# Two-layer modulated transformer with differential and latent attention and expert routing

A Trainium2 kernel in raw Bass, and a series of changes to it. Each change is traced through the code, then its result is given.

The kernel keeps the residual x in SBUF and streams weights unit by unit through the RAW = 11 slots of raw, loaded by the sync queue. ACT rounds each split unit into w_hi, DVE subtracts to get w_lo, and PE sums three products per tile into PSUM banks. Each layer normalises x, runs both attentions, adds the gated projection into x with gated_add, and then runs the dense FFN (layer 0) or the routed experts (layer 1). The engines run in parallel, and counting semaphores such as unit_done, lo_ready, acc_dve and ffn_added order them. Within DVE, link and mark count instructions on dve_step, and link also waits for the count.

## The inputs

The reference program's inputs, by name, type and shape:

~~~text
x: float32 [1, 256, 1024]
c: float32 [1, 1024]
positions: int32 [1, 256]
w_ada: float32 [2, 1024, 6144]
b_ada: float32 [2, 6144]
g_attn: float32 [2, 1024]
w_in: float32 [2, 1024, 2208]
diff_lambda: float32 [2, 4, 64]
diff_subln_g: float32 [2, 128]
rel_bias: float32 [32, 4]
mla_q_norm: float32 [2, 384]
w_uq: float32 [2, 384, 768]
mla_kv_norm: float32 [2, 256]
w_ukv: float32 [2, 256, 1024]
w_o: float32 [2, 1024, 1024]
g_ffn: float32 [2, 1024]
ffn_w1: float32 [1, 1024, 2816]
ffn_w3: float32 [1, 1024, 2816]
ffn_w2: float32 [1, 2816, 1024]
moe_router: float32 [1, 1024, 8]
moe_w1: float32 [1, 8, 1024, 2816]
moe_w3: float32 [1, 8, 1024, 2816]
moe_w2: float32 [1, 8, 2816, 1024]
g_final: float32 [1024]
~~~

## The kernel

This version passes the check below. Parts that the changes do not touch are left out, as marked.

~~~python
import math
from contextlib import ExitStack
import concourse.bass as bass
from concourse import mybir
F32 = mybir.dt.float32
F32R = mybir.dt.float32r
I32 = mybir.dt.int32
U32 = mybir.dt.uint32
ALU = mybir.AluOpType
ACT = mybir.ActivationFunctionType
AX = mybir.AxisListType
P = 128
D = 1024
SEQ = 256
TILES = SEQ // P
KC = D // P
DEPTH = 2
DIFF_HEADS = 4
MLA_HEADS = 8
QK = 64
ROPE = 32
HALF = ROPE // 2
MD = QK + ROPE
Q_RANK = 384
KV_RANK = 256
MKV = KV_RANK + ROPE
BUCKETS = 32
D_FF = 2816
FB = 256
BLOCKS = D_FF // FB
EXPERTS = 8
SLOTS = P
MAX_OVER = (2 * SEQ) // (SLOTS + 1)
MAX_PASS = EXPERTS + MAX_OVER
EPS = 1e-6
MASKED = -1e30
NB = 512
UNIT = 2048
RAW = 11
HIS = 3
THETA = 10000.0
LAM_INIT = [0.8 - 0.6 * math.exp(-0.3 * l) for l in range(DEPTH)]
THRESHOLDS = list(range(1, 17)) + [math.ceil(16 * 8 ** ((b - 16) / 16) - 1e-9) for b in range(17, BUCKETS)]
IN_GROUPS = [("mq", 1536, Q_RANK), ("mkv", 1920, MKV), ("dq", 0, 512), ("dk", 512, 512), ("dv", 1024, 512)]
def static_units():
    units = []
    def ada(l, g):
        units.extend((("ada", l, g, kh), UNIT, False) for kh in range(2))
# ... lines 49 to 69 left out
def ffn_order():
    out = []
    for j in range(BLOCKS):
        out += [("A", j), ("B", j)] + ([("C", j - 1)] if j else [])
    return out + [("C", BLOCKS - 1)]
CONSTS = {}
# ... lines 76 to 79 left out
N_CONST = _at
COLS = {}
# ... lines 82 to 86 left out
N_COLS = _at
def build(nc, x_in, pos_in, pos_cols, consts_in, cols_in, b_ada, rel_bias, diff_lambda, g_final, w_static, w_moe, out):
    UN = static_units()
    N_STATIC = len(UN)
    unit_of = {name: n for n, (name, _, _) in enumerate(UN)}
    offset, at = [], 0
    for _, cols, _ in UN:
        offset.append(at)
        at += P * cols
    split_units = [n for n, u in enumerate(UN) if u[2]]
    split_of = {UN[n][0]: h for h, n in enumerate(split_units)}
    N_SPLIT = len(split_units)
    FFN = ffn_order()
    UPP = len(FFN)
    ffn_index = {name: r for r, name in enumerate(FFN)}
    assert UPP % RAW == 0 and UPP % HIS == 0
    with ExitStack() as ctx:
        top = [(nc.sbuf_base + 63) // 64 * 64]
        def at_offset(name, shape, dt, offset):
            return nc.alloc_sbuf_tensor_at(name, shape, dt, offset=offset).ap()
        def size(shape):
            n = 4
            for s in shape[1:]:
                n *= s
            return (n + 31) // 32 * 32
        def sb(name, shape, dt=F32):
            t = at_offset(name, shape, dt, top[0])
            top[0] += size(shape)
            return t
# ... lines 116 to 120 left out
        TH = sb("TH", [P, KC, SEQ], F32R)
        TL = sb("TL", [P, KC, SEQ], F32R)
# ... lines 123 to 219 left out
        bank = [ctx.enter_context(nc.psum_tensor(f"bank{i}", [P, NB], F32)) for i in range(8)]
        bank = [b[:] for b in bank]
        ADA = bank[7]
        def const(name):
            return consts[:, CONSTS[name][0]:CONSTS[name][1]]
        def col(name):
            return cols[:, COLS[name][0]:COLS[name][1]]
# ... lines 227 to 232 left out
        def sem(name):
            return ctx.enter_context(nc.semaphore(name))
# ... lines 235 to 283 left out
        NS = len(steps)
        def n_keys(s):
            return P * (steps[s][2] + 1)
        def wait(eng, s, value):
            if not isinstance(value, int) or value > 0:
                eng.wait_ge(s, value)
        class Unit:
            def __init__(self, name, p=None):
# ... lines 292 to 301 left out
                else:
# ... lines 303 to 309 left out
                    self.hi_free = p * UPP + (n + 1 - HIS)
        def act_hi(eng, u):
            eng.wait_ge(raw_loaded[u.slot], u.loaded)
            wait(eng, unit_done, u.hi_free)
            nc.scalar.activation(w_hi[:, u.hi_slot, 0:u.cols], raw[:, u.slot, 0:u.cols], ACT.Copy).then_inc(hi_ready, 1)
        def dve_lo(eng, u):
            eng.wait_ge(hi_ready, u.ready)
            nc.vector.tensor_tensor(w_lo[:, u.slot, 0:u.cols], raw[:, u.slot, 0:u.cols],
                                    w_hi[:, u.hi_slot, 0:u.cols].bitcast(F32), ALU.subtract).then_inc(lo_ready, 1)
        def split_unit(h):
            return Unit(UN[split_units[h]][0])
        def acc_last(group):
            kind, l, *n = group
            return Unit({"in": ("in", l, *n, 1), "uq": ("uq", l, *n), "v": ("ukv", l), "wo": ("wo", l, *n, 1)}[kind])
        H_WO = [split_of[("wo", l, 0, 0)] for l in range(DEPTH)]
        block = ctx.enter_context(nc.Block())
        @block.sync
        def _(sp):
            sp.dma_start(x[:], x_in.rearrange("o (t p) n -> p (o t) n", p=P)).then_inc(x_loaded, 16)
            for n, (name, c, _) in enumerate(UN):
                if name == ("A", 3):
                    sp.wait_ge(acc_dve, 2)
                    sp.dma_start(gate_a[:], b_ada[1:2, 2 * D:3 * D].broadcast_to([P, D])).then_inc(gate_a_row, 16)
                if name == ("wo", 1, 0, 0):
                    sp.wait_ge(ffn_added, 1)
                    sp.dma_start(gate_f[:], b_ada[1:2, 5 * D:6 * D].broadcast_to([P, D])).then_inc(gate_f_row, 16)
                wait(sp, unit_done, n - RAW + 1)
                sp.dma_start(raw[:, n % RAW, 0:c],
                             w_static[offset[n]:offset[n] + P * c].rearrange("(p c) -> p c", p=P)).then_inc(raw_loaded[n % RAW], 16)
            def expert_units(p, expert):
                for r in range(UPP):
                    n = N_STATIC + r
                    sp.wait_ge(unit_done, p * UPP + (n - RAW + 1))
                    sp.dma_start(raw[:, n % RAW, :], w_moe[bass.ds(expert, 1), r].rearrange("e p c -> p (e c)"))\
                        .then_inc(raw_loaded[n % RAW], 16)
            expert_units(0, 0)
            sp.wait_ge(tables, 1)
            n_pass = sp.value_load(pass_i[0:1, MAX_PASS + 1:MAX_PASS + 2], min_val=EXPERTS, max_val=MAX_PASS)
            with sp.Fori(1, n_pass) as p:
                expert = sp.value_load(pass_i[0:1, bass.ds(p, 1)], min_val=0, max_val=EXPERTS - 1)
                expert_units(p, expert)
            sp.wait_ge(acc_dve, 4)
            sp.dma_start(gate_a[:], g_final.unsqueeze(0).broadcast_to([P, D])).then_inc(gate_a_row, 16)
            for t in range(TILES):
                sp.wait_ge(final_ready, t + 1)
                sp.dma_start(out[0, t * P:(t + 1) * P, :], xn[:, t, :]).then_inc(stored, 16)
            sp.wait_ge(stored, 16 * TILES)
        @block.gpsimd
        def _(pool):
# ... lines 359 to 361 left out
            for (kind, l), r in rms.items():
                parts = {"lat": [(0, 2, Q_RANK), (2, 4, KV_RANK)], "sub": [(0, 8, 2 * QK)]}.get(kind, [(0, 2, D)])
                pool.wait_ge(ssq_ready, r + 1)
                for a, b, width in parts:
                    nc.gpsimd.tensor_scalar(ms[:, r, a:b], ssq[:, r, a:b], 1.0 / width, EPS, ALU.mult, ALU.add).then_inc(pool_step, 1)
                    done += 1
                pool.wait_ge(pool_step, done)
# ... lines 369 to 371 left out
        def _(act):
# ... lines 373 to 380 left out
            act.dma_start(gate_a[:], b_ada[0:1, 2 * D:3 * D].broadcast_to([P, D])).then_inc(gate_a_row, 16)
            act.dma_start(gate_f[:], b_ada[0:1, 5 * D:6 * D].broadcast_to([P, D])).then_inc(gate_f_row, 16)
            act.wait_ge(small_loaded, 96)
            nc.scalar.activation(cond[:], col("c"), ACT.Silu).then_inc(silu_c, 1)
# ... lines 385 to 388 left out
            nc.scalar.activation(cos[:], ang_c[:], ACT.Sin).then_inc(trig, 1)
            def squares(event, parts):
                for i, (src, dst, c) in enumerate(parts):
                    ins = nc.scalar.activation(dst, src, ACT.Square, accum_out=ssq[:, rms[event], c:c + 1])
                ins.then_inc(ssq_ready, 1)
            def x_squares(event):
                squares(event, [(x[:, t, :], xn[:, t, :], t) for t in range(TILES)])
            def ada_partials(G):
                act.wait_ge(unit_done, Unit(("ada", *ada_groups[G], 1)).done)
                wait(act, ada_comb, G - 1)
                nc.scalar.activation(ada_p[:, G % 2, :], ADA, ACT.Copy).then_inc(ada_part, 1)
            def evac_split(fill, scale, shift):
                f, s = fill_of[fill], sfill_of[fill]
                act.wait_ge(filled, f + 1)
                wait(act, split_t, 2 * (s - 1))
                for i in range(len(scale)):
                    ins = nc.scalar.activation(h32[:, s % 2, i * SEQ:(i + 1) * SEQ], bank[4 + f % 3][:, i * SEQ:(i + 1) * SEQ],
# ... lines 406 to 411 left out
            def evac_h(kind, l):
                k = 2 * l + (kind == "f")
                base = 24 if kind == "f" else 0
                act.wait_ge(mod_ready, k + 1)
                for i in range(4):
                    c = [2 * i, 2 * i + 1]
                    evac_split((kind, l, i), [mod_a[:, k, j:j + 1] for j in c], [mod[:, l, base + j:base + j + 1] for j in c])
# ... lines 419 to 428 left out
            def attention(l):
                def copy_pT(s):
                    S = NS * l + s
                    act.wait_ge(pT_filled, S + 1)
                    wait(act, pv_done, S - 1)
                    w = 2 * n_keys(s)
                    nc.scalar.activation(pT[s % 2][:, 0:w], bank[3 + s % 2][:, 0:w], ACT.Copy).then_inc(pT_ready, 1)
                first = 4 if l == 0 else 22
                n_ada = 8 if l == 0 else 2
                for s in range(NS + 1):
                    S = NS * l + s
# ... lines 440 to 445 left out
                            nc.scalar.activation(probs[:, s % 3, hh, 0:n], probs[:, s % 3, hh, 0:n], ACT.Exp,
                                                 bias=neg_max[:, s, hh:hh + 1], accum_out=psum_p[:, s, hh:hh + 1]).then_inc(exped, 1)
                    if s:
                        copy_pT(s - 1)
            def layer_attention(l):
                h0 = split_of[("in", l, 0, 0)]
                if l == 0:
                    act.wait_ge(x_loaded, 16)
                    x_squares(("h", 0))
                    for G in range(4):
                        ada_partials(G)
                else:
                    act_hi(act, split_unit(h0 + 2))
                    act.wait_ge(ffn_added, 1)
                    x_squares(("h", 1))
                evac_h("h", l)
                if l == 0:
                    for h in range(3):
                        act_hi(act, split_unit(h))
                for gi, (name, _, w) in enumerate(IN_GROUPS):
                    act_hi(act, split_unit(h0 + 2 * gi + 3))
                    dst = {"mq": mq, "mkv": mkv, "dq": dq, "dk": dk, "dv": dv}[name]
                    evac_acc(("in", l, gi), dst[:, 0, :], dst[:, 1, :], w)
                    act_hi(act, split_unit(h0 + 2 * gi + 4))
                    if name == "mkv":
                        act.wait_ge(acc_act, acc_free[acc_of[("in", l, 1)]][1])
                        squares(("lat", l), [(mq[:, t, :], h32[:, t, 0:Q_RANK], t) for t in range(TILES)] +
                                [(mkv[:, t, 0:KV_RANK], ada_p[:, t, 0:KV_RANK], 2 + t) for t in range(TILES)])
                evac_split(("mq", l, 0), [q_gain[:, l, i:i + 1] for i in (0, 1)], None)
                evac_split(("mq", l, 1), [q_gain[:, l, 2:3]], None)
                evac_split(("ckv", l, 0), [kv_gain[:, l, i:i + 1] for i in (0, 1)], None)
                for qk in range(2):
                    for hp in range(2):
                        evac_copy(("dT", l, qk, hp), dT[:, qk, hp, :])
                for u in range(2):
                    evac_acc(("uq", l, u), qfull[:, 0, u * 384:(u + 1) * 384], qfull[:, 1, u * 384:(u + 1) * 384], 384)
                evac_acc(("kn", l), kfull[:, 0, :, 0:QK], kfull[:, 1, :, 0:QK], NB,
                         lambda s: s.rearrange("p (h d) -> p h d", d=QK))
                evac_acc(("v", l), vm[:, 0, :], vm[:, 1, :], NB)
                for qk in range(2):
                    for hp in range(4):
                        evac_copy(("mT", l, qk, hp), mT[0:MD, qk, hp, :], MD)
                attention(l)
                act.wait_ge(o_ready, NS * l + 8)
                squares(("sub", l), [(o[:, t, h * P:(h + 1) * P], h32[:, 0, (4 * t + h) % 4 * P:((4 * t + h) % 4 + 1) * P]
                                      if t == 0 else h32[:, 1, h * P:(h + 1) * P], 4 * t + h)
                                     for t in range(TILES) for h in range(DIFF_HEADS)])
                for i in range(3):
                    act_hi(act, split_unit(H_WO[l] + i))
                for i in range(4):
                    evac_split(("o", l, i), [o_scale[:, l, j:j + 1] for j in (2 * i, 2 * i + 1)], None)
                act_hi(act, split_unit(H_WO[l] + 3))
                for i in range(3 if l == 0 else 0):
                    act_hi(act, split_unit(H_WO[l] + 4 + i))
                if l == 1:
                    for i in range(2):
                        act_hi(act, Unit(i, 0))
                act.wait_ge(acc_dve, 2 * (l + 1))
                x_squares(("f", l))
                evac_h("f", l)
            def silu_part(j, tiles, up, base_s):
                act.wait_ge(unit_done, up.done)
                wait(act, act_done, base_s + tiles * j)
                for t in range(tiles):
                    b = bank[4 + t] if tiles == 2 else bank[2 + j % 2]
# ... lines 511 to 533 left out
            def evac_gathered(base):
                for b in range(2):
                    act.wait_ge(gathered, base * 2 + (b + 1))
                    if b == 0:
                        wait(act, xg_split, base * 2)
                    for c in range(4 * b, 4 * b + 4):
                        ins = nc.scalar.activation(xg32[:, c, :], bank[5 + b][:, (c % 4) * P:(c % 4 + 1) * P], ACT.Identity,
# ... lines 541 to 575 left out
        def _(dve):
            steps_done = [0]
            def link(ins):
                steps_done[0] += 1
                ins.then_inc(dve_step, 1)
                dve.wait_ge(dve_step, steps_done[0])
            def mark(ins):
                steps_done[0] += 1
                ins.then_inc(dve_step, 1)
                return steps_done[0]
            mark(nc.vector.memset(ones[:], 1.0))
# ... lines 587 to 624 left out
            def bias_steps():
                for b in range(BUCKETS - 1):
                    wait(dve, dve_step, last_far[b % 2])
                    link(nc.vector.tensor_scalar(far[:, b % 2, :], dist[:], float(THRESHOLDS[b]), None, ALU.is_ge))
                    for h in range(DIFF_HEADS):
                        dve.wait_ge(dve_step, last_bias[h])
                        last_bias[h] = mark(nc.vector.scalar_tensor_tensor(
                            bias[:, h, :], far[:, b % 2, :], rb_step[:, b, h:h + 1], bias[:, h, :], ALU.mult, ALU.add))
# ... lines 633 to 635 left out
            def bias_more(n):
                for _ in range(n):
                    next(bias_work, None)
            def ada_take(G):
                l, g = ada_groups[G]
                dve.wait_ge(ada_comb, G + 1)
                if g in (4, 5, 10, 11):
                    gate, row = (gate_a, gate_a_row) if g < 6 else (gate_f, gate_f_row)
                    dve.wait_ge(row, 16 * (l + 1))
                    half = gate[:, (g % 2) * NB:(g % 2 + 1) * NB]
                    nc.vector.scalar_tensor_tensor(half, ADA, 1.0, half, ALU.add, ALU.add).then_inc(ada_used, 1)
                else:
                    nc.vector.tensor_tensor(mod[:, l, 4 * g:4 * g + 4], ADA[:, 0:4], b_col[:, l, 4 * g:4 * g + 4], ALU.add).then_inc(ada_used, 1)
                if g in (3, 9):
                    k = 2 * l + (g == 9)
                    dve.wait_ge(ada_used, G + 1)
                    base, gain = (8, g_attn) if g == 3 else (32, g_ffn)
                    nc.vector.scalar_tensor_tensor(mod_a[:, k, :], mod[:, l, base:base + 8], 1.0, gain[:, l, :], ALU.add, ALU.mult).then_inc(mod_ready, 1)
            def normalise_x(event):
                r = rms[event]
                dve.wait_ge(rstd_ready, r + 1)
                for t in range(TILES):
                    ins = nc.vector.tensor_scalar(xn[:, t, :], x[:, t, :], rstd[:, r, t:t + 1], None, ALU.mult)
                ins.then_inc(xn_ready, 1)
            def split_fill(fill, chunk, n):
                f, s = fill_of[fill], sfill_of[fill]
                dve.wait_ge(evacuated, f + 1)
                src = h32[:, s % 2, 0:n * SEQ]
                hi = TH[:, chunk:chunk + n, :].rearrange("p c t -> p (c t)")
                lo = TL[:, chunk:chunk + n, :].rearrange("p c t -> p (c t)")
                nc.vector.tensor_copy(hi, src).then_inc(split_t, 1)
                dve.wait_ge(split_t, 2 * s + 1)
                nc.vector.tensor_tensor(lo, src, hi.bitcast(F32), ALU.subtract).then_inc(split_t, 1)
            def rope(src1, src2, dst1, dst2, shape, first):
                c, s = cos[:], sin[:]
                if len(shape) == 4:
                    c, s = (a.unsqueeze(2).to_broadcast(shape) for a in (c, s))
                n = shape[1] * shape[-1] * (shape[2] if len(shape) == 4 else 1)
                def part(i):
                    v = rot[:, i, 0:n]
                    if len(shape) == 4:
                        return v.rearrange("p (t h i) -> p t h i", t=shape[1], h=shape[2])
                    return v.rearrange("p (t i) -> p t i", t=shape[1])
                for i, (a, b) in enumerate(((src1, c), (src2, s), (src2, c), (src1, s))):
                    last = mark(nc.vector.tensor_tensor(part(i), a, b, ALU.mult))
                dve.wait_ge(dve_step, last)
                mark(nc.vector.tensor_tensor(dst1, part(0), part(1), ALU.subtract))
                return nc.vector.tensor_tensor(dst2, part(2), part(3), ALU.add)
            def attention(l):
                kinds = {}
                def take_o(s):
                    S = NS * l + s
                    kind, hp, t, m = steps[s]
                    b = bank[5 + s % 2]
                    dve.wait_ge(recip, S + 1)
                    if kind == "diff" and m == 1:
                        link(nc.vector.tensor_scalar(rec_lam[:, s, :], rec[:, s, :], neg_lam[:, l:l + 1], None, ALU.mult))
                    dve.wait_ge(pv_done, S + 1)
                    if kind == "mla":
                        dst = o[:, t, NB + hp * P:NB + (hp + 1) * P].rearrange("p (a d) -> p a d", a=2)
                        nc.vector.tensor_tensor(dst, b[:, 0:P].rearrange("p (a d) -> p a d", a=2),
                                                rec[:, s, :].unsqueeze(2).to_broadcast([P, 2, QK]), ALU.mult).then_inc(o_ready, 1)
                    elif m == 0:
                        dst = o[:, t, hp * 2 * P:(hp + 1) * 2 * P].rearrange("p (a d) -> p a d", a=2)
                        nc.vector.tensor_tensor(dst, b[:, 0:2 * P].rearrange("p (a d) -> p a d", a=2),
                                                rec[:, s, :].unsqueeze(2).to_broadcast([P, 2, P]), ALU.mult).then_inc(o_ready, 1)
                    else:
                        dve.wait_ge(o_ready, S)
                        for hh in range(2):
                            dst = o[:, t, (2 * hp + hh) * P:(2 * hp + hh + 1) * P]
                            ins = nc.vector.scalar_tensor_tensor(dst, b[:, hh * P:(hh + 1) * P], rec_lam[:, s, hh:hh + 1], dst, ALU.mult, ALU.add)
                        ins.then_inc(o_ready, 1)
                first = 4 if l == 0 else 22
                n_ada = 8 if l == 0 else 2
                for s in range(NS + 2):
                    S = NS * l + s
                    if s < NS:
# ... lines 713 to 723 left out
                        w = probs[:, s % 3, :, 0:n]
                        nc.vector.scalar_tensor_tensor(w, b, scale, add, ALU.mult, ALU.add).then_inc(soft, 1)
                        dve.wait_ge(soft, 2 * S + 1)
                        nc.vector.tensor_reduce(neg_max[:, s, :], w, AX.X, ALU.max, negate=True).then_inc(soft, 1)
                    if 1 <= s <= NS:
                        dve.wait_ge(exped, 2 * S)
                        nc.vector.reciprocal(rec[:, s - 1, :], psum_p[:, s - 1, :]).then_inc(recip, 1)
                    if s >= 2 and s % 2 == 0 and s // 2 <= n_ada:
                        ada_take(first + s // 2 - 1)
                    if s >= 2:
                        take_o(s - 2)
            def layer_attention(l):
                h0 = split_of[("in", l, 0, 0)]
                if l == 1:
                    dve_lo(dve, split_unit(h0 + 2))
                normalise_x(("h", l))
                if l == 0:
                    for G in range(4):
                        bias_more(2)
                        ada_take(G)
                for i in range(4):
                    split_fill(("h", l, i), 2 * i, 2)
                if l == 0:
                    for h in range(3):
                        dve_lo(dve, split_unit(h))
                for gi in range(5):
                    dve_lo(dve, split_unit(h0 + 2 * gi + 3))
                    bias_more(2)
                    dve_lo(dve, split_unit(h0 + 2 * gi + 4))
                    bias_more(2)
                    if gi == 2:
                        r = rms[("lat", l)]
                        dve.wait_ge(rstd_ready, r + 1)
                        for t in range(TILES):
                            nc.vector.tensor_scalar(mq[:, t, :], mq[:, t, :], rstd[:, r, t:t + 1], None, ALU.mult)
                            ins = nc.vector.tensor_scalar(mkv[:, t, 0:KV_RANK], mkv[:, t, 0:KV_RANK], rstd[:, r, 2 + t:3 + t], None, ALU.mult)
                        ins.then_inc(xn_ready, 1)
                split_fill(("mq", l, 0), 0, 2)
                split_fill(("mq", l, 1), 2, 1)
                split_fill(("ckv", l, 0), 4, 2)
                bias_more(BUCKETS)
                dve.wait_ge(trig, 2)
                dve.wait_ge(split_t, 2 * (sfill_of[("ckv", l, 0)] + 1))
                k1, k2 = mkv[:, :, KV_RANK:KV_RANK + HALF], mkv[:, :, KV_RANK + HALF:MKV]
                link(rope(k1, k2, k1, k2, [P, TILES, HALF], True))
                dve.wait_ge(acc_act, acc_free[acc_of[("v", l)]][1])
                for t in range(TILES):
                    mark(nc.vector.tensor_copy(kfull[:, t, :, QK:MD], mkv[:, t, KV_RANK:MKV].unsqueeze(1).to_broadcast([P, MLA_HEADS, ROPE])))
                q4 = qfull[:].rearrange("p t (h d) -> p t h d", d=MD)
                q1, q2 = q4[:, :, :, QK:QK + HALF], q4[:, :, :, QK + HALF:MD]
                rope(q1, q2, q1, q2, [P, TILES, MLA_HEADS, HALF], False).then_inc(roped, 1)
                attention(l)
                r = rms[("sub", l)]
                dve.wait_ge(rstd_ready, r + 1)
                for t in range(TILES):
# ... lines 779 to 781 left out
                for i in range(3):
                    dve_lo(dve, split_unit(H_WO[l] + i))
                for i in range(4):
                    split_fill(("o", l, i), 2 * i, 2)
                dve_lo(dve, split_unit(H_WO[l] + 3))
                for nh in range(2):
                    q = acc_of[("wo", l, nh)]
                    if nh == 1:
                        for i in range(2):
                            dve_lo(dve, split_unit(H_WO[l] + 4 + i) if l == 0 else Unit(i, 0))
                    dve.wait_ge(unit_done, acc_last(("wo", l, nh)).done)
                    cs = slice(nh * NB, (nh + 1) * NB)
                    wait(dve, acc_dve, 2 * l + nh)
                    gated_add(gate_a, [(2 * (q % 2) + t, t, cs) for t in range(TILES)]).then_inc(acc_dve, 1)
                if l == 0:
                    dve_lo(dve, split_unit(H_WO[l] + 6))
                normalise_x(("f", l))
                for i in range(4):
                    split_fill(("f", l, i), 2 * i, 2)
            def gated_add(gate, parts):
                scaled, added = [], []
                wait(dve, dve_step, steps_done[0])
                for i in range(len(parts) + 1):
                    if i < len(parts):
                        b, t, cs = parts[i]
                        if i >= 2:
                            dve.wait_ge(dve_step, added[i - 2])
                        scaled.append(mark(nc.vector.tensor_tensor(tmp[:, i % 2, :], bank[b], gate[:, cs], ALU.mult)))
                    if i:
                        b, t, cs = parts[i - 1]
                        dve.wait_ge(dve_step, scaled[i - 1])
                        ins = nc.vector.tensor_tensor(x[:, t, cs], x[:, t, cs], tmp[:, (i - 1) % 2, :], ALU.add)
                        if i < len(parts):
                            added.append(mark(ins))
                return ins
            def act_part(j, tiles, base_s):
                for t in range(tiles):
                    dve.wait_ge(silu_done, base_s + (tiles * j + t + 1))
                    if t == 0:
                        wait(dve, aT_filled, (base_s if isinstance(base_s, int) else base_s - BLOCKS) + j)
                    b = bank[4 + t] if tiles == 2 else bank[2 + j % 2]
                    nc.vector.tensor_tensor(act_f[:, t, :], b[:, FB:2 * FB], silu[:, t, :], ALU.mult).then_inc(act_done, 1)
            def aT_lo_part(j, tiles, base_h):
                dve.wait_ge(aT_hi_ready, base_h + (j + 1))
                b = bank[6 if tiles == 2 else 4]
                w = 2 * P * tiles
                nc.vector.tensor_tensor(aT[tiles][1][:, j % 2, 0:w], b[:, 0:w], aT[tiles][0][:, j % 2, 0:w].bitcast(F32), ALU.subtract).then_inc(aT_lo_ready, 1)
            layer_attention(0)
            h0 = split_of[("A", 0)]
            for j in range(BLOCKS):
                dve_lo(dve, split_unit(h0 + ffn_index[("A", j)] + 3))
                if j:
                    aT_lo_part(j - 1, 2, 0)
                act_part(j, 2, 0)
                dve_lo(dve, split_unit(h0 + ffn_index[("B", j)] + 3))
                if j:
                    dve_lo(dve, split_unit(h0 + ffn_index[("C", j - 1)] + 3))
                if j < 10:
                    ada_take(12 + j)
            aT_lo_part(BLOCKS - 1, 2, 0)
            dve.wait_ge(unit_done, Unit(("C", BLOCKS - 1)).done)
            gated_add(gate_f, [(b, b // 2, slice((b % 2) * NB, (b % 2 + 1) * NB)) for b in range(4)]).then_inc(ffn_added, 1)
            layer_attention(1)
            dve.wait_ge(xn_ready, 8)
            xn2 = xn[:].rearrange("p t n -> p (t n)")
            hi2, lo2 = (a[:].rearrange("p t n -> p (t n)") for a in (xn_hi, xn_lo))
            link(nc.vector.tensor_copy(hi2, xn2))
            link(nc.vector.tensor_tensor(lo2, xn2, hi2.bitcast(F32), ALU.subtract))
            link(nc.vector.tensor_copy(router_hi[:], col("router")))
            nc.vector.tensor_tensor(router_lo[:], col("router"), router_hi[:].bitcast(F32), ALU.subtract).then_inc(xn_split, 1)
            dve.wait_ge(routed, 1)
            link(nc.vector.tensor_copy(rl[:].rearrange("p t e -> p (t e)"), bank[7][:, 0:TILES * EXPERTS]))
            for t in range(TILES):
                link(nc.vector.max(top_v[:, t, :], rl[:, t, :]))
# ... lines 856 to 910 left out
            with dve.Fori(0, n_pass) as p:
# ... lines 912 to 932 left out
                for b in range(2):
                    dve.wait_ge(y_hi_ready, p * 2 + (b + 1))
                    cs = slice(b * NB, (b + 1) * NB)
                    nc.vector.tensor_tensor(y_lo[:, cs], bank[b], y_hi[:, cs].bitcast(F32), ALU.subtract).then_inc(y_lo_ready, 1)
                for i in range(4):
                    t, cs = i // 2, slice((i % 2) * NB, (i % 2 + 1) * NB)
                    dve.wait_ge(scattered, p * 4 + (i + 1))
                    nc.vector.scalar_tensor_tensor(moe_out[:, t, cs], bank[4 + i], gate_t[:, t, bass.ds(p, 1)], moe_out[:, t, cs],
                                                   ALU.mult, ALU.add).then_inc(moe_added, 1)
            dve.wait_ge(moe_added, n_pass * 4)
            for t in range(TILES):
                link(nc.vector.tensor_tensor(moe_out[:, t, :], moe_out[:, t, :], gate_f[:], ALU.mult))
                nc.vector.tensor_tensor(x[:, t, :], x[:, t, :], moe_out[:, t, :], ALU.add).then_inc(moe_in_x, 1)
            r = rms[("final", 1)]
            dve.wait_ge(rstd_ready, r + 1)
# ... lines 948 to 951 left out
        def _(pe):
            def products(dst, first, last, hi, lo, u, cs):
                wh, wl = w_hi[:, u.hi_slot, cs], w_lo[:, u.slot, cs]
                nc.tensor.matmul(dst, hi, wh, start=first, stop=False)
                nc.tensor.matmul(dst, hi, wl, start=False, stop=False)
                return nc.tensor.matmul(dst, lo, wh, start=False, stop=last)
            def chunk(c, t):
                ts = slice(t * P, (t + 1) * P)
                return TH[:, c, ts], TL[:, c, ts]
            def ada_unit(G, kh):
# ... lines 962 to 964 left out
                if kh == 0:
                    wait(pe, ada_used, G)
                for k in range(4):
                    ins = nc.tensor.matmul(ADA[32 * k:32 * k + 32, :], cond_rep[:, 4 * kh + k, :], raw[:, u.slot, k * NB:(k + 1) * NB],
                                           start=(kh == 0), stop=(kh == 1), tile_position=(0, 32 * k))
                ins.then_inc(unit_done, 1)
            def ada_combine(G):
                l, g = ada_groups[G]
                pe.wait_ge(ada_part, G + 1)
                if g in (4, 5, 10, 11):
                    ins = nc.tensor.matmul(ADA, const("selrow"), ada_p[:, G % 2, :], start=True, stop=True)
                else:
                    for c in range(4):
                        ins = nc.tensor.matmul(ADA[:, c:c + 1], ada_p[:, G % 2, c * P:(c + 1) * P], const("selrow")[:, 0:1], start=True, stop=True)
                ins.then_inc(ada_comb, 1)
            def fill(name, blocks, need=None):
                f = fill_of[name]
                wait(pe, evacuated, f - 2)
                for i, (src, rows) in enumerate(blocks):
                    ins = nc.tensor.transpose(bank[4 + f % 3][0:rows, i * P:(i + 1) * P], src, ident)
                ins.then_inc(filled, 1)
            def fill_tokens(kind, l, src, chunks):
                for i in range((chunks + 1) // 2):
                    cs = [c for c in (2 * i, 2 * i + 1) if c < chunks]
                    fill((kind, l, i), [(src(t, c), P) for c in cs for t in range(TILES)])
            def acc_group(group, units, chunks_of, width, col_of=None):
# ... lines 991 to 994 left out
                for i, u in enumerate(units):
                    pe.wait_ge(lo_ready, u.ready)
                    cks = chunks_of[i]
                    for k, c in enumerate(cks):
# ... lines 999 to 1004 left out
            def run_group(group, units, chunks_of, width):
                for i, ins in acc_group(group, units, chunks_of, width):
                    ins.then_inc(unit_done, 1)
            def attention(l):
                def score(s):
                    S = NS * l + s
# ... lines 1011 to 1024 left out
                def transpose_probs(s):
                    S = NS * l + s
# ... lines 1027 to 1035 left out
                def values(s):
                    S = NS * l + s
# ... lines 1038 to 1055 left out
                for s in range(NS + 2):
# ... lines 1057 to 1064 left out
                    if s < 2 * n_ada:
                        G = first + s // 2
                        ada_unit(G, s % 2)
            def layer_attention(l):
                pe.wait_ge(xn_ready, rms[("h", l)] + 1)
                fill_tokens("h", l, lambda t, c: xn[:, t, c * P:(c + 1) * P], KC)
                pe.wait_ge(split_t, 2 * (sfill_of[("h", l, 3)] + 1))
                for gi, (_, _, w) in enumerate(IN_GROUPS):
                    run_group(("in", l, gi), [Unit(("in", l, gi, kh)) for kh in range(2)], [range(4), range(4, 8)], w)
                pe.wait_ge(xn_ready, rms[("lat", l)] + 1)
                fill_tokens("mq", l, lambda t, c: mq[:, t, c * P:(c + 1) * P], 3)
                fill_tokens("ckv", l, lambda t, c: mkv[:, t, c * P:(c + 1) * P], 2)
                pe.wait_ge(acc_act, acc_free[acc_of[("in", l, 4)]][1])
                for qk, src in ((0, dq), (1, dk)):
                    for hp in range(2):
                        fill(("dT", l, qk, hp), [(src[:, t, (2 * hp + hh) * P:(2 * hp + hh + 1) * P], P) for hh in range(2) for t in range(TILES)])
                pe.wait_ge(split_t, 2 * (sfill_of[("ckv", l, 0)] + 1))
                for u in range(2):
                    run_group(("uq", l, u), [Unit(("uq", l, u))], [range(3)], 384)
                u = Unit(("ukv", l))
                for n, name in enumerate(("kn", "v")):
                    q = acc_of[(name, l)]
                    pe.wait_ge(*acc_free[q - 2])
                    pe.wait_ge(lo_ready, u.ready)
                    for k in range(2):
                        for t in range(TILES):
                            hi, lo = chunk(4 + k, t)
                            off = k * D + n * NB
                            ins = products(bank[2 * (q % 2) + t], k == 0, k == 1, hi, lo, u, slice(off, off + NB))
                    ins.then_inc(kn_done if n == 0 else unit_done, 1)
                pe.wait_ge(roped, l + 1)
                for qk in range(2):
                    for hp in range(4):
                        def src(t, h):
                            return qfull[:, t, h * MD:(h + 1) * MD] if qk == 0 else kfull[:, t, h, :]
                        fill(("mT", l, qk, hp), [(src(t, 2 * hp + hh), MD) for hh in range(2) for t in range(TILES)])
                attention(l)
                pe.wait_ge(o_ready, NS * (l + 1))
                pe.wait_ge(xn_ready, rms[("sub", l)] + 1)
                fill_tokens("o", l, lambda t, c: o[:, t, c * P:(c + 1) * P], KC)
                pe.wait_ge(split_t, 2 * (sfill_of[("o", l, 3)] + 1))
                for nh in range(2):
                    run_group(("wo", l, nh), [Unit(("wo", l, nh, kh)) for kh in range(2)], [range(4), range(4, 8)], NB)
                pe.wait_ge(xn_ready, rms[("f", l)] + 1)
                fill_tokens("f", l, lambda t, c: xn[:, t, c * P:(c + 1) * P], KC)
                pe.wait_ge(split_t, 2 * (sfill_of[("f", l, 3)] + 1))
            def up_half(j, kh, tiles, u, stationary, base_s):
                pe.wait_ge(lo_ready, u.ready)
                if kh == 0:
                    wait(pe, act_done, base_s + (2 * j if tiles == 2 else j - 1))
                for k in range(4):
                    for t in range(tiles):
                        hi, lo = stationary(4 * kh + k, t)
                        b = bank[4 + t] if tiles == 2 else bank[2 + j % 2]
                        ins = products(b, kh == 0 and k == 0, kh == 1 and k == 3, hi, lo, u, slice(k * NB, (k + 1) * NB))
                ins.then_inc(unit_done, 1)
            def transpose_act(j, tiles, base_s, base_h):
                pe.wait_ge(act_done, base_s + tiles * (j + 1))
                wait(pe, aT_lo_ready, base_h + j)
                b = bank[6 if tiles == 2 else 4]
                for c in range(2):
                    for t in range(tiles):
                        i = c * tiles + t
                        ins = nc.tensor.transpose(b[:, i * P:(i + 1) * P], act_f[:, t, c * P:(c + 1) * P], ident)
                ins.then_inc(aT_filled, 1)
            def down(j, tiles, u, base_h):
                pe.wait_ge(aT_lo_ready, base_h + (j + 1))
                pe.wait_ge(lo_ready, u.ready)
                for c in range(2):
                    for t in range(tiles):
                        i = c * tiles + t
                        hi, lo = aT[tiles][0][:, j % 2, i * P:(i + 1) * P], aT[tiles][1][:, j % 2, i * P:(i + 1) * P]
                        for half in range(2):
                            ins = products(bank[2 * t + half], j == 0 and c == 0, j == BLOCKS - 1 and c == 1, hi, lo, u,
                                           slice(c * D + half * NB, c * D + (half + 1) * NB))
                ins.then_inc(unit_done, 1)
# ... lines 1141 to 1145 left out
            layer_attention(0)
            pe.wait_ge(acc_dve, 2)
            for j in range(BLOCKS):
                up_half(j, 0, 2, Unit(("A", j)), chunk, 0)
                if j:
                    transpose_act(j - 1, 2, 0, 0)
                up_half(j, 1, 2, Unit(("B", j)), chunk, 0)
                if j:
                    down(j - 1, 2, Unit(("C", j - 1)), 0)
                if j < 10:
                    for kh in range(2):
                        ada_unit(12 + j, kh)
                    ada_combine(12 + j)
            transpose_act(BLOCKS - 1, 2, 0, 0)
            down(BLOCKS - 1, 2, Unit(("C", BLOCKS - 1)), 0)
            pe.wait_ge(ffn_added, 1)
            layer_attention(1)
            pe.wait_ge(xn_split, 1)
            for t in range(TILES):
                for c in range(KC):
                    hi, lo = chunk(c, t)
                    rh, rlo = router_hi[:, c * EXPERTS:(c + 1) * EXPERTS], router_lo[:, c * EXPERTS:(c + 1) * EXPERTS]
                    dst = bank[7][:, t * EXPERTS:(t + 1) * EXPERTS]
                    nc.tensor.matmul(dst, hi, rh, start=(c == 0), stop=False)
                    nc.tensor.matmul(dst, hi, rlo, start=False, stop=False)
                    ins = nc.tensor.matmul(dst, lo, rh, start=False, stop=(c == KC - 1))
            ins.then_inc(routed, 1)
            pe.wait_ge(chosen, 2)
# ... lines 1174 to 1190 left out
            def slots_chunk(c, t):
                return xg_hi[:, c, :], xg_lo[:, c, :]
# ... lines 1193 to 1195 left out
            with pe.Fori(0, n_pass) as p:
# ... lines 1197 to 1218 left out
                for i in range(4):
                    t, cs = i // 2, slice((i % 2) * NB, (i % 2 + 1) * NB)
                    nc.tensor.matmul(bank[4 + i], token_of[:, t * P:(t + 1) * P], y_hi[:, cs], start=True, stop=False)
                    nc.tensor.matmul(bank[4 + i], token_of[:, t * P:(t + 1) * P], y_lo[:, cs], start=False, stop=True).then_inc(scattered, 1)
                pe.wait_ge(moe_added, p * 4 + 4)
def _chunks(w, width):
    k, n = w.shape
    return w.reshape(k // P, P, n).transpose(1, 0, 2).reshape(P, -1)
# ... lines 1227 to 1263 left out
    def columns(v):
        return v.reshape(-1, P).T
# ... lines 1266 to 1283 left out
def kernel(**inputs):
# ... lines 1285 to 1290 left out
    for name, a in _pack({k: _np.asarray(v) for k, v in inputs.items()}, _np).items():
        arrays[f"in_{name}"] = a
        args.append(nc.dram_tensor(f"in_{name}", a.shape, _mybir.dt.from_np(a.dtype), kind="ExternalInput").ap())
    out = nc.dram_tensor("out", (1, SEQ, D), F32, kind="ExternalOutput").ap()
# ... lines 1295 to 1297 left out
~~~

## The check

Each version is built for the chip and then run in the instruction-level simulator with its race detector on. The run must end, and the outputs must be finite and agree with the reference within bounds. A version can fail by a data race (a PSUM bank conflict among them), a semaphore race, a deadlock, NaN or inf, wrong values, a read of memory that it has not written, or a refusal by the build. The simulator fills memory that was never written with NaN and refuses most reads of bytes that still belong to an earlier tile.

## Change 1, to the kernel above

~~~diff
--- before.py
+++ after.py
@@ -331,7 +331,7 @@
                     sp.wait_ge(acc_dve, 2)
                     sp.dma_start(gate_a[:], b_ada[1:2, 2 * D:3 * D].broadcast_to([P, D])).then_inc(gate_a_row, 16)
                 if name == ("wo", 1, 0, 0):
-                    sp.wait_ge(ffn_added, 1)
+                    sp.wait_ge(ffn_added, 4)
                     sp.dma_start(gate_f[:], b_ada[1:2, 5 * D:6 * D].broadcast_to([P, D])).then_inc(gate_f_row, 16)
                 wait(sp, unit_done, n - RAW + 1)
                 sp.dma_start(raw[:, n % RAW, 0:c],
@@ -455,8 +455,7 @@
                     for G in range(4):
                         ada_partials(G)
                 else:
-                    act_hi(act, split_unit(h0 + 2))
-                    act.wait_ge(ffn_added, 1)
+                    act.wait_ge(ffn_added, 4)
                     x_squares(("h", 1))
                 evac_h("h", l)
                 if l == 0:
@@ -734,8 +733,6 @@
                         take_o(s - 2)
             def layer_attention(l):
                 h0 = split_of[("in", l, 0, 0)]
-                if l == 1:
-                    dve_lo(dve, split_unit(h0 + 2))
                 normalise_x(("h", l))
                 if l == 0:
                     for G in range(4):
@@ -763,7 +760,6 @@
                 split_fill(("ckv", l, 0), 4, 2)
                 bias_more(BUCKETS)
                 dve.wait_ge(trig, 2)
-                dve.wait_ge(split_t, 2 * (sfill_of[("ckv", l, 0)] + 1))
                 k1, k2 = mkv[:, :, KV_RANK:KV_RANK + HALF], mkv[:, :, KV_RANK + HALF:MKV]
                 link(rope(k1, k2, k1, k2, [P, TILES, HALF], True))
                 dve.wait_ge(acc_act, acc_free[acc_of[("v", l)]][1])
@@ -791,7 +787,6 @@
                             dve_lo(dve, split_unit(H_WO[l] + 4 + i) if l == 0 else Unit(i, 0))
                     dve.wait_ge(unit_done, acc_last(("wo", l, nh)).done)
                     cs = slice(nh * NB, (nh + 1) * NB)
-                    wait(dve, acc_dve, 2 * l + nh)
                     gated_add(gate_a, [(2 * (q % 2) + t, t, cs) for t in range(TILES)]).then_inc(acc_dve, 1)
                 if l == 0:
                     dve_lo(dve, split_unit(H_WO[l] + 6))
@@ -799,20 +794,11 @@
                 for i in range(4):
                     split_fill(("f", l, i), 2 * i, 2)
             def gated_add(gate, parts):
-                scaled, added = [], []
-                wait(dve, dve_step, steps_done[0])
-                for i in range(len(parts) + 1):
-                    if i < len(parts):
-                        b, t, cs = parts[i]
-                        if i >= 2:
-                            dve.wait_ge(dve_step, added[i - 2])
-                        scaled.append(mark(nc.vector.tensor_tensor(tmp[:, i % 2, :], bank[b], gate[:, cs], ALU.mult)))
-                    if i:
-                        b, t, cs = parts[i - 1]
-                        dve.wait_ge(dve_step, scaled[i - 1])
-                        ins = nc.vector.tensor_tensor(x[:, t, cs], x[:, t, cs], tmp[:, (i - 1) % 2, :], ALU.add)
-                        if i < len(parts):
-                            added.append(mark(ins))
+                for i, (b, t, cs) in enumerate(parts):
+                    link(nc.vector.tensor_tensor(tmp[:, i % 2, :], bank[b], gate[:, cs], ALU.mult))
+                    ins = nc.vector.tensor_tensor(x[:, t, cs], x[:, t, cs], tmp[:, i % 2, :], ALU.add)
+                    if i < len(parts) - 1:
+                        link(ins)
                 return ins
             def act_part(j, tiles, base_s):
                 for t in range(tiles):
@@ -840,7 +826,8 @@
                     ada_take(12 + j)
             aT_lo_part(BLOCKS - 1, 2, 0)
             dve.wait_ge(unit_done, Unit(("C", BLOCKS - 1)).done)
-            gated_add(gate_f, [(b, b // 2, slice((b % 2) * NB, (b % 2 + 1) * NB)) for b in range(4)]).then_inc(ffn_added, 1)
+            for b in range(4):
+                gated_add(gate_f, [(b, b // 2, slice((b % 2) * NB, (b % 2 + 1) * NB))]).then_inc(ffn_added, 1)
             layer_attention(1)
             dve.wait_ge(xn_ready, 8)
             xn2 = xn[:].rearrange("p t n -> p (t n)")
@@ -1158,7 +1145,7 @@
                     ada_combine(12 + j)
             transpose_act(BLOCKS - 1, 2, 0, 0)
             down(BLOCKS - 1, 2, Unit(("C", BLOCKS - 1)), 0)
-            pe.wait_ge(ffn_added, 1)
+            pe.wait_ge(ffn_added, 4)
             layer_attention(1)
             pe.wait_ge(xn_split, 1)
             for t in range(TILES):
~~~

The change makes gated_add sequential, calls it once per bank with ffn_added counted to 4, and drops the acc_dve wait, a split_t wait and layer 1's separate splitting of h0 + 2. Two things are to be checked: whether every multiply into tmp[:, 0] is ordered after the previous add's read, and whether every split unit gets its act_hi and dve_lo so that hi_ready and lo_ready reach u.ready.

At the FFN's end `gated_add` is called four times with a one-entry list, so `i` is 0 each time and every multiply writes `tmp[:, 0, :]`. `link` waits for that multiply, then the add reads `tmp[:, 0, :]`. Since `len(parts) - 1` is 0, `if i < len(parts) - 1` is false: the add increments `ffn_added` and never `dve_step`. The call for b = 1 opens directly with its multiply. The newest count that DVE has waited for belongs to the multiply of b = 0, the instruction in front of the add. A place in the queue does not show that the add has finished, so the write of `tmp[:, 0, :]` for b = 1 is unordered against that add's read. This is a data race.

In layer 1, `dve_lo` of `split_unit(h0 + 2)` stood only in the deleted lines. The group loop starts at `h0 + 3`, and the FFN loop stops at offset 34, two units past the 33 of `FFN`. One unit is never split, which is a second fault. `layer_attention(1)` comes after the four calls, so the race on `tmp` is met first.

Verdict: it fails with a data race.

Result: the version failed with a data race.

~~~text
RaceCondition: Single-core race (core 0)
WRITE(tmp_67) without proper synchronization with prior op READ(tmp_67) which is DVE instruction #441, but this WRITE is only synchronized with DVE instructions through #440.
Prior Instruction I-2849 : DVE TensorTensor wait:S[dve_step]>=208 out=[dt.float32@x_52_set:[[2048, 128], [1, 512]]] in=[dt.float32@x_52_set:[[2048, 128], [1, 512]], dt.float32@tmp_67_set:[[1024, 128], [1, 512]]] op=AluOpType.add  update:S[ffn_added]++1
Current Instruction I-2850 : DVE TensorTensor out=[dt.float32@tmp_67_set:[[1024, 128], [1, 512]]] in=[dt.float32@bank1_set:[[512, 128], [1, 512]], dt.float32@gate_f_56_set+512:[[1024, 128], [1, 512]]] op=AluOpType.mult  update:S[dve_step]++1
~~~

## Change 2, to the kernel above

~~~diff
--- before.py
+++ after.py
@@ -799,20 +799,11 @@
                 for i in range(4):
                     split_fill(("f", l, i), 2 * i, 2)
             def gated_add(gate, parts):
-                scaled, added = [], []
-                wait(dve, dve_step, steps_done[0])
-                for i in range(len(parts) + 1):
-                    if i < len(parts):
-                        b, t, cs = parts[i]
-                        if i >= 2:
-                            dve.wait_ge(dve_step, added[i - 2])
-                        scaled.append(mark(nc.vector.tensor_tensor(tmp[:, i % 2, :], bank[b], gate[:, cs], ALU.mult)))
-                    if i:
-                        b, t, cs = parts[i - 1]
-                        dve.wait_ge(dve_step, scaled[i - 1])
-                        ins = nc.vector.tensor_tensor(x[:, t, cs], x[:, t, cs], tmp[:, (i - 1) % 2, :], ALU.add)
-                        if i < len(parts):
-                            added.append(mark(ins))
+                for i, (b, t, cs) in enumerate(parts):
+                    link(nc.vector.tensor_tensor(tmp[:, i % 2, :], bank[b], gate[:, cs], ALU.mult))
+                    ins = nc.vector.tensor_tensor(x[:, t, cs], x[:, t, cs], tmp[:, i % 2, :], ALU.add)
+                    if i < len(parts) - 1:
+                        link(ins)
                 return ins
             def act_part(j, tiles, base_s):
                 for t in range(tiles):
~~~

The change replaces gated_add's two-stage pipeline and its opening dve_step wait with a sequential loop that links each multiply and every add but the last. Two things are to be checked: whether each add into x starts only after its multiply's write of tmp has finished, and whether the first write of tmp is ordered after the earlier DVE accesses that the opening dve_step wait covered.

Each multiply goes through `link`, which raises `steps_done[0]` by one, attaches one `dve_step` increment and waits for the new total. `dve_step` reaches that total only when every marked instruction so far has incremented it, this multiply included. The add that reads `tmp[:, i % 2, :]` is issued after the wait, so it reads finished bytes.

Among the printed lines only `gated_add` uses `tmp`. Its marked instructions are the multiplies and all adds but the last, and `link` has waited for each before the call returns, so the opening wait has nothing of theirs left to cover. Calls have two or four parts, so the unlinked last add reads `tmp[:, 1, :]`, while a call's first multiply writes `tmp[:, 0, :]`.

That last add is ordered elsewhere. In the wo loop it is `wait(dve, acc_dve, 2 * l + nh)`. Before the FFN call, PE passed `pe.wait_ge(acc_dve, 2)` and DVE waits for PE's `unit_done`. Before layer 1, `pe.wait_ge(ffn_added, 1)` and `unit_done` do the same.

Verdict: it passes the check.

Result: the version passed the check.

## Change 3, on top of change 2

~~~diff
--- before.py
+++ after.py
@@ -791,7 +791,6 @@
                             dve_lo(dve, split_unit(H_WO[l] + 4 + i) if l == 0 else Unit(i, 0))
                     dve.wait_ge(unit_done, acc_last(("wo", l, nh)).done)
                     cs = slice(nh * NB, (nh + 1) * NB)
-                    wait(dve, acc_dve, 2 * l + nh)
                     gated_add(gate_a, [(2 * (q % 2) + t, t, cs) for t in range(TILES)]).then_inc(acc_dve, 1)
                 if l == 0:
                     dve_lo(dve, split_unit(H_WO[l] + 6))
~~~

The change removes the DVE's wait on acc_dve before gated_add in the wo loop, with gated_add in its sequential, linked form. Two things are to be checked: whether the nh = 0 call's last add has finished reading tmp[:, 1] before the nh = 1 call writes it, and whether acc_dve at 2 * (l + 1) means that both halves of x are written.

In the nh = 0 call the add for t = 1 reads `tmp[:, 1, :]` and increments only `acc_dve`. The nh = 1 pass then issues two `dve_lo`, waits for `unit_done`, and links its t = 0 multiply into `tmp[:, 0, :]` and its t = 0 add. Only after both waits does the multiply into `tmp[:, 1, :]` go out. The two linked instructions stand behind the nh = 0 add in DVE's in-order queue. The Trainium skill, on its page "PSUM — Partial Sum Buffer", calls VectorE's queue strict FIFO, and the check orders an access behind all DVE instructions "through" the newest one waited for, so their completion means that the earlier read is over. `tmp[:, 0, :]` was last read by the nh = 0 add for t = 0, which was linked.

`acc_dve` gains one per call from the t = 1 add: 1 and 2 in layer 0, 3 and 4 in layer 1. The t = 0 add of the same call was already waited for by `link`. A count of `2 * (l + 1)` therefore stands for all four adds of the layer, both tiles in columns 0 to 511 and 512 to 1023. The deleted line made no increment.

Verdict: it passes the check.

Result: the version passed the check.

## Change 4, to the kernel above

~~~diff
--- before.py
+++ after.py
@@ -791,7 +791,6 @@
                             dve_lo(dve, split_unit(H_WO[l] + 4 + i) if l == 0 else Unit(i, 0))
                     dve.wait_ge(unit_done, acc_last(("wo", l, nh)).done)
                     cs = slice(nh * NB, (nh + 1) * NB)
-                    wait(dve, acc_dve, 2 * l + nh)
                     gated_add(gate_a, [(2 * (q % 2) + t, t, cs) for t in range(TILES)]).then_inc(acc_dve, 1)
                 if l == 0:
                     dve_lo(dve, split_unit(H_WO[l] + 6))
~~~

The change removes the DVE's wait on acc_dve before gated_add in the wo loop, with gated_add in its pipelined form. Two things are to be checked: whether acc_dve at 2 * (l + 1) means that both halves of x are written, and whether the nh = 0 call's last add, which increments acc_dve and not dve_step, is ordered before the nh = 1 call's write of tmp[:, 1].

`acc_dve` gains one per call from the add for t = 1: 1 and 2 in layer 0, 3 and 4 in layer 1. The t = 0 add stands ahead of it in the same in-order queue, so `2 * (l + 1)` covers both column halves of `x`. That place holds.

Let k be `steps_done[0]` when the nh = 0 call enters its loop. The multiplies into `tmp[:, 0, :]` and `tmp[:, 1, :]` take k + 1 and k + 2, and the t = 0 add takes k + 3. The t = 1 add waits for k + 2, reads `tmp[:, 1, :]` and increments only `acc_dve`. The nh = 1 call's opening wait asks for k + 3, the instruction before that add. `hi_ready` counts ACT and `unit_done` counts PE.

The t = 0 multiply follows, and with i = 1 the test `if i >= 2` is false, so the multiply into `tmp[:, 1, :]` goes out unwaited. Its write races with the nh = 0 read. The in-order queue does not close this: the check asks for a completion that DVE has waited for, and DVE has waited for none at or past that add.

Verdict: it fails with a data race.

Result: the version failed with a data race.

~~~text
RaceCondition: Single-core race (core 0)
WRITE(tmp_67) without proper synchronization with prior op READ(tmp_67) which is DVE instruction #345, but this WRITE is only synchronized with DVE instructions through #344.
Prior Instruction I-2650 : DVE TensorTensor wait:S[dve_step]>=203 out=[dt.float32@x_52_set+1024:[[2048, 128], [1, 512]]] in=[dt.float32@x_52_set+1024:[[2048, 128], [1, 512]], dt.float32@tmp_67_set+512:[[1024, 128], [1, 512]]] op=AluOpType.add  update:S[acc_dve]++1
Current Instruction I-2658 : DVE TensorTensor out=[dt.float32@tmp_67_set+512:[[1024, 128], [1, 512]]] in=[dt.float32@bank1_set:[[512, 128], [1, 512]], dt.float32@gate_a_55_set+512:[[1024, 128], [1, 512]]] op=AluOpType.mult  update:S[dve_step]++1
~~~

## Change 5, to the kernel above

~~~diff
--- before.py
+++ after.py
@@ -1109,7 +1109,6 @@
                 fill_tokens("f", l, lambda t, c: xn[:, t, c * P:(c + 1) * P], KC)
                 pe.wait_ge(split_t, 2 * (sfill_of[("f", l, 3)] + 1))
             def up_half(j, kh, tiles, u, stationary, base_s):
-                pe.wait_ge(lo_ready, u.ready)
                 if kh == 0:
                     wait(pe, act_done, base_s + (2 * j if tiles == 2 else j - 1))
                 for k in range(4):
~~~

The change removes the PE's wait on lo_ready for u.ready at the start of up_half. Two things are to be checked: whether unit_done from up_half implies that dve_lo has finished reading the raw slot that sp then reloads, and whether the matmuls in products read w_hi and w_lo only after act_hi and dve_lo have written them for that unit.

`dve_lo` reads `raw[:, u.slot, 0:u.cols]`, and the last matmul of `up_half` increments `unit_done`, on which sp reloads that slot. With the wait gone, nothing in `up_half` at kh = 1 ties the increment to `lo_ready`, so a reload may overtake `dve_lo`. This fault is met second, because the matmuls read `w_lo` before they increment.

On DVE, pass j = 1 splits offset `ffn_index[("A", 1)] + 3` = 5, `("A", 2)`, before `act_part(j, 2, 0)`, and offset `ffn_index[("B", 1)] + 3` = 6, `("B", 2)`, after it. On PE, `down` for block 0 waits for `("C", 0)`, split in pass 0, and `ada_unit(13, 0)` waits for `ada_used` at 13, also from pass 0. `up_half` for j = 2, kh = 0 waits for `act_done` at 4, which covers `("A", 2)` but not `("B", 2)`. `transpose_act` for block 1 waits for `act_done` 4 and `aT_lo_ready` 1, both earlier on DVE than the `("B", 2)` split.

`up_half` for j = 2, kh = 1 then waits for nothing. The second matmul in `products` reads `wl` while `dve_lo` of `("B", 2)` may still be writing it. That is a data race on `w_lo`, and a chip could multiply stale weights.

Verdict: it fails with a data race.

Result: the version failed with a data race.

~~~text
RaceCondition: Single-core race (core 0)
READ(w_lo_50) without proper synchronization with prior op WRITE(w_lo_50) which is DVE instruction #372, but this READ is only synchronized with DVE instructions through #371.
Prior Instruction I-2705 : DVE TensorTensor wait:S[hi_ready]>=24 out=[dt.float32r@w_lo_50_set+14336:[[22528, 128], [1, 2048]]] in=[dt.float32@raw_49_set+14336:[[22528, 128], [1, 2048]], dt.float32@w_hi_51_set+4096:[[6144, 128], [1, 2048]]] op=AluOpType.subtract  update:S[lo_ready]++1
Current Instruction I-4805 :  PE Matmult out=[dt.float32@bank4_set:[[512, 128], [1, 512]]] in=[dt.float32r@w_lo_50_set+14336:[[22528, 128], [1, 512]], dt.float32r@TH_53_set+1024:[[2048, 128], [1, 128]]] start_tensor_calc=False stop_tensor_calc=False tile_size=(128, 128) tile_position=(0, 0) 
~~~
